# A change to a kernel

A Trainium2 kernel in Tile. Each change is traced through the code before it is run; then its result is given, and at the end why.

## The inputs

From the reference program:

~~~python
D_MODEL = 2048
BATCH = 1
SEQ = 256
DEPTH = 1
EPS = 1e-6
NEG = -1e30
Q_BLOCK = 128
MLA_HEADS = 8
MLA_Q_LORA = 512
MLA_KV_LORA = 256
MLA_NOPE = 128
MLA_ROPE = 64
MLA_V = 128
ROPE_THETA = 10000.0
NSA_HEADS = 16
NSA_GROUPS = 2
NSA_HPG = NSA_HEADS // NSA_GROUPS
NSA_DK = 64
CMP_LEN = 32
CMP_STRIDE = 16
CMP_HIDDEN = 128
SLC_LEN = 64
SLC_TOPK = 16
WINDOW = 512
FORCE_SCORE = 1e4
MIX_WIDTH = MLA_HEADS * MLA_V + NSA_HEADS * NSA_DK
IN_SIZES = (MLA_Q_LORA, MLA_KV_LORA, MLA_ROPE, NSA_HEADS * NSA_DK) + (NSA_GROUPS * NSA_DK,) * 6 + (3 * NSA_HEADS,)
IN_COLS = sum(IN_SIZES)
D_FF = -(-8 * D_MODEL // (3 * 256)) * 256
kernel_name = 'hybrid_mla_nsa_parallel_heads'
_drawn_inputs = setup_inputs
def setup_inputs(seed: int = 0) -> dict:
    key = jax.random.key(seed)
    ks = jax.random.split(key, 24)
    f32 = jnp.float32
    def nrm(k, shape, fan_in):
        return jax.random.normal(k, shape, f32) * (fan_in ** -0.5)
    def gain(k, shape):
        return 1.0 + 0.01 * jax.random.normal(k, shape, f32)
    L = DEPTH
    return {
        'x': jax.random.normal(ks[0], (BATCH, SEQ, D_MODEL), f32),
        'attn_norm_g': gain(ks[1], (L, D_MODEL)),
        'w_in': nrm(ks[2], (L, D_MODEL, IN_COLS), D_MODEL),
        'mla_q_norm_g': gain(ks[3], (L, MLA_Q_LORA)),
        'mla_kv_norm_g': gain(ks[4], (L, MLA_KV_LORA)),
        'w_uq': nrm(ks[5], (L, MLA_Q_LORA, MLA_HEADS * (MLA_NOPE + MLA_ROPE)), MLA_Q_LORA),
        'w_uk': nrm(ks[6], (L, MLA_KV_LORA, MLA_HEADS * MLA_NOPE), MLA_KV_LORA),
        'w_uv': nrm(ks[7], (L, MLA_KV_LORA, MLA_HEADS * MLA_V), MLA_KV_LORA),
        'cmp_pos_k': 0.1 * jax.random.normal(ks[8], (L, CMP_LEN, NSA_DK), f32),
        'cmp_pos_v': 0.1 * jax.random.normal(ks[9], (L, CMP_LEN, NSA_DK), f32),
        'w_cmp_k1': nrm(ks[10], (L, CMP_LEN * NSA_DK, CMP_HIDDEN), CMP_LEN * NSA_DK),
        'w_cmp_k2': nrm(ks[11], (L, CMP_HIDDEN, NSA_DK), CMP_HIDDEN),
        'w_cmp_v1': nrm(ks[12], (L, CMP_LEN * NSA_DK, CMP_HIDDEN), CMP_LEN * NSA_DK),
        'w_cmp_v2': nrm(ks[13], (L, CMP_HIDDEN, NSA_DK), CMP_HIDDEN),
        'w_o': nrm(ks[14], (L, MIX_WIDTH, D_MODEL), MIX_WIDTH),
        'ffn_norm_g': gain(ks[15], (L, D_MODEL)),
        'w_gate': nrm(ks[16], (L, D_MODEL, D_FF), D_MODEL),
        'w_up': nrm(ks[17], (L, D_MODEL, D_FF), D_MODEL),
        'w_down': nrm(ks[18], (L, D_FF, D_MODEL), D_FF),
        'final_norm_g': gain(ks[19], (D_MODEL,)),
    }
def setup_inputs(seed=0):
    import zlib
    import numpy as np
    out = dict(_drawn_inputs(seed))
    spreads = {}
    factors = {'attn_norm_g': 8.0,
     'mla_q_norm_g': 8.0,
     'mla_kv_norm_g': 8.0,
     'cmp_pos_k': 8.0,
     'ffn_norm_g': 30.265,
     'final_norm_g': 33.868,
     'cmp_pos_v': 8.0}
    for name, (base, spread) in spreads.items():
        noise = np.random.default_rng([zlib.crc32(name.encode()), seed]).standard_normal(out[name].shape)
        drawn = base * np.exp(spread * noise) if base else spread * noise
        out[name] = jnp.asarray(drawn.astype(out[name].dtype))
    for name, factor in factors.items():
        out[name] = (out[name] * factor).astype(out[name].dtype)
    return out
~~~

## The kernel

This version passes the check below.

~~~python
from contextlib import ExitStack
import numpy as np
import concourse.bass as bass
import concourse.tile as tile
from concourse import mybir
from concourse._compat import with_exitstack
F32 = mybir.dt.float32
F32R = mybir.dt.float32r
BF16 = mybir.dt.bfloat16
AF = mybir.ActivationFunctionType
ALU = mybir.AluOpType
AX = mybir.AxisListType
P = 128
S = 256
D = 2048
KD = D // P
FF = 5632
NF = FF // P
NFH = NF // 2
EPS = 1e-6
NEG = -1e30
C_Q, C_KV, C_KR, C_NQ = 0, 512, 768, 832
C_KC, C_VC, C_KS, C_VS, C_KW, C_VW, C_G = 1856, 1984, 2112, 2240, 2368, 2496, 2624
G1W = 880
KSW = 544
MLA_SCALE = 192.0 ** -0.5
NSA_SCALE = 0.125
def program():
    s = [("w", ("g1", k)) for k in range(KD)]
    def w(*keys):
        return [("w", k) for k in keys]
    def A(name, i):
        return [(name, i, 0), (name, i, 1)]
    s += [("rb0",)] + w(("q", 0, 0)) + [("gates",)] + w(("q", 0, 1), ("w1k", 0), ("q", 1, 0))
    s += [("rope_k",)] + w(("w1k", 1), ("q", 1, 1), ("w1v", 0), ("cq", 0, 0))
    s += [("ck",)] + w(("w1v", 1), ("cq", 0, 1))
    extra = [A("cq", 1), A("cq", 2), A("cq", 3), A("ckv", 0), A("ckv", 1), [("uk", 0)],
             [("uk", 1), ("uv", 0), ("uv", 1)], [("uq", 0), ("uq", 1), ("uq", 2)],
             [("woN", 0, 0), ("uq", 3), ("woN", 0, 1)]]
    after = {(0, 3): [("cv",)], (3, 0): [("ssq", "q")], (3, 3): [("rb", "q")],
             (5, 0): [("ssq", "kv")], (5, 1): [("rb", "kv")], (8, 0): [("rope", 0)], (8, 1): [("rope", 1)]}
    late = []
    for p in range(9):
        d = (A("q", p + 2) if p + 2 < 8 else []) + extra[p]
        if p < 8:
            s += [("qk", p, 0)]
        for i, k in enumerate(d):
            s += w(k)
            if i == 0 and p > 0:
                s += late + [("t", p - 1, 0)]
            if i == 1:
                if p < 8:
                    s += [("qk", p, 1)]
                if p > 0:
                    s += [("tc", p - 1)]
            if i == 2 and p > 0:
                s += [("pv", p - 1, 0), ("t", p - 1, 1)]
                late = [("pv", p - 1, 1), ("pvc", p - 1)]
            s += after.get((p, i), [])
    s += [("mqk", 0)]
    extra = [[("woN", 0, 2), ("woN", 0, 3)]]
    for dg in range(1, 4):
        extra += [([("uq", 3 + dg)] if dg < 3 else []) + [("woN", dg, 0), ("woN", dg, 1)],
                  [("woN", dg, 2), ("woN", dg, 3)]]
    for m in range(1, 8):
        d = extra[m - 1]
        s += w(d[0]) + (late if m == 1 else []) + [("mqk", m), ("mt", m - 1)] + w(*d[1:]) + [("mpv", m - 1)]
    s += w(("woM", 0, 0)) + [("mt", 7)] + w(("woM", 0, 1)) + [("mpv", 7)] + w(("woM", 0, 2), ("woM", 0, 3))
    for dg in range(1, 4):
        s += w(("woM", dg, 0), ("woM", dg, 1)) + [("tp", dg - 1)] + w(("woM", dg, 2), ("woM", dg, 3))
    for h in range(2):
        for f in range(h * NFH, (h + 1) * NFH):
            if f == 0:
                s += w(("gate", 0, 0), ("up", 0, 0)) + [("tp", 3)] + w(("gate", 1, 0), ("up", 1, 0))
                s += [("rb2",)] + w(("gate", 0, 1), ("up", 0, 1), ("gate", 1, 1), ("up", 1, 1))
            elif f > 1:
                s += w(*A("gate", f), *A("up", f))
        s += [("w", ("down", h, dg, j)) for dg in range(4) for j in range(NFH // 2)]
    return s
def plan():
    return [k[1] for k in program() if k[0] == "w"]
def width(key):
    return G1W if key[0] == "g1" else 1024
class Stream:
    DMA_AHEAD = 3
    SPLIT_AHEAD = 2
    def __init__(self, nc, pool, order, src):
        self.nc, self.pool, self.order, self.src = nc, pool, order, src
        self.raw, self.done = {}, {}
        self.nd = self.ns = self.nu = 0
        self.cuts = {0: (0, 368, G1W)}
        self.apart = {}
        self.share = 0
    def _dma(self, upto):
        while self.nd < min(upto, len(self.order)):
            i = self.nd
            w = width(self.order[i])
            t = self.pool.tile([P, 1024], F32, tag="wraw", name=f"wraw{i}", bufs=self.DMA_AHEAD)
            cut = self.cuts.get(i, (0, w))
            for c0, c1 in zip(cut, cut[1:]):
                self.nc.sync.dma_start(t[:, c0:c1], self.src(i)[:, c0:c1])
            self.raw[i] = t
            self.nd += 1
    def _split(self, upto):
        nc = self.nc
        while self.ns < min(upto, len(self.order)):
            i = self.ns
            self._dma(i + 1)
            raw = self.raw.pop(i)
            if self.order[i][0] in ("w1k", "w1v"):
                self.done[i] = raw
            else:
                w = width(self.order[i])
                if i in self.apart:
                    hi, lo = (self.apart[i].tile([P, 1024], F32R, name=f"w{n}{i}") for n in ("hi", "lo"))
                else:
                    hi, lo = (self.pool.tile([P, 1024], F32R, tag=f"w{n}", name=f"w{n}{i}", bufs=3)
                              for n in ("hi", "lo"))
                cut = self.cuts.get(i, (0, w))
                for c0, c1 in zip(cut, cut[1:]):
                    nc.scalar.copy(hi[:, c0:c1], raw[:, c0:c1])
                    c2 = c1 - self.share
                    nc.vector.tensor_sub(lo[:, c0:c2], raw[:, c0:c2], hi[:, c0:c2].bitcast(F32))
                    if c2 < c1:
                        nc.gpsimd.tensor_sub(lo[:, c2:c1], raw[:, c2:c1], hi[:, c2:c1].bitcast(F32))
                self.done[i] = (hi, lo)
            self.ns += 1
    def get(self, key):
        i = self.nu
        assert self.order[i] == key, (self.order[i], key)
        self.nu += 1
        self._dma(i + self.DMA_AHEAD)
        self._split(i + self.SPLIT_AHEAD)
        return self.done.pop(i)
@with_exitstack
def layer_kernel(ctx: ExitStack, tc: tile.TileContext, a: dict, out: bass.AP):
    nc = tc.nc
    order = plan()
    i_w = [i for i, k in enumerate(order) if k[0] != "g1"][0]
    def wsrc(i):
        return a["g1"][i] if i < i_w else a["w"][i - i_w]
    cp = ctx.enter_context(tc.tile_pool(name="consts", bufs=1))
    wp = ctx.enter_context(tc.tile_pool(name="weights", bufs=1))
    W = Stream(nc, wp, order, wsrc)
    gcols = cp.tile([P, 38], F32, name="gcols")
    identb = cp.tile([P, P], BF16, name="identb")
    maskb = cp.tile([P, 2, P], BF16, name="maskb")
    cst1 = cp.tile([P, 544], F32, name="cst1")
    ident, maskf, w2 = cst1[:, 0:128], cst1[:, 128:256], cst1[:, 256:384]
    VM = cst1[:, 384:448].rearrange("p (t h c) -> p t h c", t=2, h=2)
    VV = cst1[:, 448:512].rearrange("p (t h c) -> p t h c", t=2, h=2)
    posk, posv = cst1[:, 512:528], cst1[:, 528:544]
    cst2 = cp.tile([P, 640], F32, name="cst2")
    perm, cosT, sinT = cst2[:, 0:128], cst2[:, 128:384], cst2[:, 384:640]
    dummy = cp.tile([P, 2], F32, name="dummy")
    half = cp.tile([P, 2], F32, name="half")
    ones = cp.tile([P, 1], F32, name="ones")
    x = cp.tile([P, 2, D], F32, name="x")
    RB = cp.tile([P, S], F32, name="RB")
    RBq = cp.tile([P, S], F32, name="RBq")
    RBkv = cp.tile([P, S], F32, name="RBkv")
    rstd = cp.tile([P, 4, 2], F32, name="rstd")
    ssq = cp.tile([P, 2, 2, 4], F32, name="ssq")
    gates = cp.tile([P, 2, 48], F32, name="gates")
    oT = cp.tile([P, 16, 2, S], F32R, name="oT")
    nc.gpsimd.memset(half, -0.5)
    nc.gpsimd.memset(ones, 1.0)
    nc.sync.dma_start(gcols, a["gcols"])
    nc.scalar.activation(dummy, half, AF.Exp)
    def rms_rstd(dst, ss, n):
        nc.vector.tensor_scalar(dst, ss, 1.0 / n, EPS, op0=ALU.mult, op1=ALU.add)
        nc.gpsimd.tensor_tensor(dst, dst, half, op=ALU.pow)
    def bcast_rows(dst, col, ps):
        for t in range(2):
            nc.tensor.transpose(ps[:, t * P:(t + 1) * P], col[:, t:t + 1].to_broadcast([P, P]), ident)
        nc.scalar.copy(dst, ps[:, 0:S])
    def mmA(ps, hi, lo, act, start, stop):
        nc.tensor.matmul(ps[0:hi.shape[1], :], hi, act, start=start, stop=False)
        nc.tensor.matmul(ps[0:hi.shape[1], 0:S], lo, act[:, 0, :], start=False, stop=stop)
    def mm3(ps, hi, lo, act, start, stop):
        nc.tensor.matmul(ps, hi, act[:, 0, :], start=start, stop=False)
        nc.tensor.matmul(ps, hi, act[:, 1, :], start=False, stop=False)
        nc.tensor.matmul(ps, lo, act[:, 0, :], start=False, stop=stop)
    ps = ctx.enter_context(tc.tile_pool(name="ps", bufs=1, space=bass.MemoryType.PSUM))
    def bank(tag, name):
        return ps.tile([P, 512], F32, tag=tag, name=name, bufs=2 if tag in ("ds", "PT") else 1)
    def bank2(name):
        return ps.tile([P, 2, 512], F32, tag="S1", name=name)
    ctx.enter_context(tc.manual_schedule(engines={mybir.EngineType.PE}))
    steps = iter(program())
    att = ctx.enter_context(ExitStack())
    hp = ctx.enter_context(tc.tile_pool(name="hT", bufs=1))
    ap = att.enter_context(tc.tile_pool(name="att", bufs=1))
    def square_sum(t, i):
        sq = ap.tile([P, 512], F32, tag="scr", name="sq", bufs=3)
        nc.scalar.activation(sq, x[:, t, i * 512:(i + 1) * 512], AF.Square, accum_out=ssq[:, 0, t, i:i + 1])
    def evac(pt, rb, name, rows=P, tag="u"):
        u = ap.tile([P, S], F32, tag=tag, name=f"u_{name}", bufs=2 if tag == "u" else 1)
        nc.vector.tensor_mul(u[:rows], pt[:rows, 0:S], rb[:rows])
        return u
    def evac2(pt, rb, name):
        u = ap.tile([P, 2, S], F32, tag="scr", name=f"u_{name}", bufs=3)
        nc.vector.tensor_mul(u, pt.rearrange("p (a c) -> p a c", a=2), rb[:, None, :].to_broadcast([P, 2, S]))
        return u
    hT = hp.tile([P, KD, 2, S], F32R, tag="big", name="hT")
    KS = [ap.tile([P, KSW], F32R, name=f"KS{g}") for g in range(2)]
    KA = [ap.tile([P, KSW], F32R, name=f"KA{g}") for g in range(2)]
    ps_k = [bank("ds", "ps_kc"), bank("ds", "ps_vc"), bank("S0", "ps_krg")]
    s1 = bank2("ps_kskw")
    ps_k += [s1[:, 0, :], s1[:, 1, :]]
    ps_v = [bank("PT", "ps_v0"), bank("PT", "ps_v1")]
    cols = [(0, 128), (128, 256), (256, 368), (368, 496), (496, 624)]
    def after(dst):
        nc.gpsimd.tensor_copy(dst, lo[:, 0:1].bitcast(F32))
    xcs = {}
    for k in range(KD):
        if k in (0, 1, 6, 10):
            c0 = (k + 3) // 4 * 4 if k < 6 else k + 2
            t = xcs[c0] = ap.tile([P, 4, S], F32, tag="xt", name=f"xt{c0}", bufs=2)
            if k == 0:
                nc.sync.dma_start(t[:, 0:1, :], a["xT"][:, 0:1, :])
                W._dma(1)
                nc.sync.dma_start(t[:, 1:4, :], a["xT"][:, 1:4, :])
            else:
                after(t[:, 0, 0:1])
                nc.sync.dma_start(t, a["xT"][:, c0:c0 + 4, :])
        xc = xcs[k - k % 4]
        if k == 3:
            after(cst1[:, 0:1])
            nc.sync.dma_start(cst1, a["c1"])
        if k in (5, 7, 9, 11):
            i = (k - 5) // 2
            t, xs = i // 2, slice(i % 2 * 1024, i % 2 * 1024 + 1024)
            after(x[:, t, xs.start:xs.start + 1])
            nc.sync.dma_start(x[:, t, xs], a["x"][:, t, xs])
        if k == 13:
            after(cst2[:, 0:1])
            nc.sync.dma_start(cst2, a["c2"])
        if k == 14:
            nc.vector.tensor_copy(identb, ident)
            nc.vector.tensor_copy(maskb, maskf[:, None, :].to_broadcast([P, 2, P]))
            for g in range(2):
                nc.gpsimd.dma_start(KA[g][64:70, :], a["augk"])
            for t in range(2):
                for i in range(4):
                    square_sum(t, i)
            nc.vector.tensor_reduce(ssq[:, 1, :, 0], ssq[:, 0, :, :], axis=AX.X, op=ALU.add)
            rms_rstd(rstd[:, 0, :], ssq[:, 1, :, 0], D)
        nc.scalar.activation(hT[:, k, 0, :], xc[:, k % 4, :], AF.Copy, scale=gcols[:, k:k + 1])
        nc.vector.scalar_tensor_tensor(hT[:, k, 1, :], xc[:, k % 4, :], gcols[:, k:k + 1],
                                       hT[:, k, 0, :].bitcast(F32), op0=ALU.mult, op1=ALU.subtract)
        assert next(steps) == ("w", ("g1", k))
        hi, lo = W.get(("g1", k))
        st, sp = k == 0, k == KD - 1
        for pt, (c0, c1) in zip(ps_k, cols):
            mm3(pt[0:c1 - c0, 0:S], hi[:, c0:c1], lo[:, c0:c1], hT[:, k], st, sp)
        for t in range(2):
            h_, l_ = hT[:, k, 0, t * P:(t + 1) * P], hT[:, k, 1, t * P:(t + 1) * P]
            nc.tensor.matmul(ps_v[t][:, 0:S], h_, hi[:, 624:880], start=st, stop=False)
            nc.tensor.matmul(ps_v[t][:, 0:S], h_, lo[:, 624:880], start=False, stop=False)
            nc.tensor.matmul(ps_v[t][:, 0:S], l_, hi[:, 624:880], start=False, stop=sp)
    assert next(steps) == ("rb0",)
    bcast_rows(RB, rstd[:, 0, :], bank("O", "ps_rb"))
    kc = evac(ps_k[0], RB, "kc")
    vc = evac(ps_k[1], RB, "vc")
    krg = evac(ps_k[2], RB, "krg", rows=112, tag="krg")
    def blocks_of(src, pos, name):
        t = ap.tile([P, 768], F32, tag="e", name=f"bl_{name}", bufs=4)
        bl = t[:, 0:512].rearrange("p (j g c) -> p j g c", j=16, g=2)
        k2 = t[:, 512:768].rearrange("p (g m) -> p g m", g=2)
        nc.gpsimd.memset(t[:, 0:512], 0.0)
        for g in range(2):
            for l in range(2):
                nc.scalar.copy(k2[64 * l:64 * l + 64, g, :], src[64 * g:64 * g + 64, l:S:2])
        for g in range(2):
            for j in (0, 8):
                nc.gpsimd.tensor_tensor(bl[:, j:j + 8, g, 0:15],
                                        k2[:, g, j:j + 120].rearrange("p (c l) -> p l c", l=8),
                                        pos[:, j:j + 8, None].to_broadcast([P, 8, 15]), op=ALU.add)
        return bl
    def put_keys(u, off, name):
        khi = ap.tile([P, S], F32R, tag="scr", name=f"kh_{name}", bufs=3)
        nc.scalar.copy(khi, u)
        kv = [t.rearrange("p (a c) -> p a c", a=2)[:, :, off:off + P] for t in KS]
        ka = [t.rearrange("p (a c) -> p a c", a=2)[:, :, off:off + P] for t in KA]
        for g in range(2):
            r = slice(64 * g, 64 * g + 64)
            hv = khi[r].bitcast(F32).rearrange("p (a c) -> p a c", a=2)
            uv = u[r].rearrange("p (a c) -> p a c", a=2)
            nc.vector.tensor_copy(kv[g][0:64], hv)
            nc.scalar.copy(kv[g][64:128], hv)
            nc.vector.tensor_sub(ka[g][0:64], uv, hv)
    bl = {"k": blocks_of(kc, posk, "k"), "v": blocks_of(vc, posv, "v")}
    put_keys(evac(ps_k[3], RB, "ks"), 0, "ks")
    put_keys(evac(ps_k[4], RB, "kw"), P, "kw")
    V = ap.tile([P, 2, 4, 2, 64], F32R, name="V")
    for t in range(2):
        vf = ap.tile([P, S], F32, tag="u", name=f"vf{t}", bufs=2)
        nc.vector.tensor_scalar(vf, ps_v[t][:, 0:S], rstd[:, 0, t:t + 1], None, op0=ALU.mult)
        vf4 = vf.rearrange("p (b c) -> p b c", b=4)
        nc.scalar.copy(V[:, t, :, 0, :], vf4)
        nc.vector.tensor_sub(V[:, t, :, 1, :], vf4, V[:, t, :, 0, :].bitcast(F32))
    def do_gates():
        gp = bank("S0", "ps_g")
        for t in range(2):
            nc.tensor.transpose(gp[:, t * P:t * P + 112], krg[0:112, t * P:(t + 1) * P], ident[0:112, 0:112])
        nc.scalar.activation(gates, gp[:, 0:S].rearrange("p (t c) -> p t c", t=2)[:, :, 64:112], AF.Exp, scale=-1.0)
        nc.vector.tensor_scalar(gates, gates, 1.0, None, op0=ALU.add)
        nc.vector.reciprocal(gates, gates)
        gc = gates[:, :, 0:48:3]
        nc.vector.tensor_mul(gc, gc, VV[:, :, 0, :])
    VCS = [ap.tile([80, 2, 64], F32R, name=f"VCS{g}") for g in range(2)]
    PCT = ap.tile([80, 512], F32R, name="PCT")
    PCE = [ap.tile([P, 2, 2, 80], F32R, name=f"PCE{i}") for i in range(2)]
    for t in VCS + PCE:
        nc.gpsimd.memset(t.bitcast(F32), 0.0)
    st = {}
    def compress_hidden(which, j, w):
        if j == 0:
            st["h" + which] = bank("PT" if which == "k" else "O", f"ps_h{which}")
        for jj in range(8):
            nc.tensor.matmul(st["h" + which][:, 0:32], w[:, jj * P:(jj + 1) * P], bl[which][:, 8 * j + jj, :, :],
                             start=j == 0 and jj == 0, stop=j == 1 and jj == 7)
        if j == 1:
            e = ap.tile([P, 32], F32, tag="he", name=f"he{which}")
            hs = ap.tile([P, 32], F32, tag="hs" + which, name=f"hs{which}")
            hid = st["h" + which][:, 0:32]
            nc.scalar.activation(e, hid, AF.Exp, scale=-1.0)
            nc.vector.tensor_scalar(e, e, 1.0, None, op0=ALU.add)
            nc.vector.reciprocal(e, e)
            nc.vector.tensor_mul(hs, hid, e)
            st["hs" + which] = hs
    def compress_keys():
        o = st["hk"][:, 256:512]
        nc.tensor.matmul(o[0:64, 0:32], w2[:, 0:64], st["hsk"], start=True, stop=True)
        for g in range(2):
            src = o[0:64, 16 * g:16 * g + 16]
            nc.scalar.copy(KS[g][0:64, 256:272], src)
            nc.scalar.copy(KS[g][64:128, 256:272], src)
            nc.vector.tensor_sub(KA[g][0:64, 256:272], src, KS[g][0:64, 256:272].bitcast(F32))
    def compress_values():
        o = st["hv"][:, 256:512]
        for g in range(2):
            nc.tensor.matmul(o[0:16, 64 * g:64 * g + 64], st["hsv"][:, 16 * g:16 * g + 16], w2[:, 64:128],
                             start=True, stop=True)
        for g in range(2):
            src = o[0:16, 64 * g:64 * g + 64]
            for r in (0, 64):
                nc.scalar.copy(VCS[g][r:r + 16, 0, :], src)
            nc.vector.tensor_sub(VCS[g][32:48, 0, :], src, VCS[g][0:16, 0, :].bitcast(F32))
    def nsa_q(p, pt):
        qs = ap.tile([P, 2, S], F32R, tag="qs", name=f"qs{p}", bufs=2)
        qa = ap.tile([P, 2, S], F32R, tag="qa", name=f"qa{p}", bufs=2)
        nc.gpsimd.dma_start(qa[64:70], a["augq"][:, 2 * p:2 * p + 2, :])
        u = evac(pt, RB, f"q{p}")
        nc.scalar.copy(qs[0:64, 0, :], u[0:64])
        nc.scalar.copy(qs[64:128, 1, :], u[64:128])
        nc.vector.tensor_sub(qs[64:128, 0, :], u[0:64], qs[0:64, 0, :].bitcast(F32))
        nc.vector.tensor_sub(qs[0:64, 1, :], u[64:128], qs[64:128, 1, :].bitcast(F32))
        nc.gpsimd.tensor_copy(qa[0:64, 0, :], qs[0:64, 0, :].bitcast(F32))
        nc.scalar.copy(qa[0:64, 1, :], qs[64:128, 1, :].bitcast(F32))
        st["q", p] = qs, qa
    def nsa_scores(p, hh):
        g, h = p // 4, 2 * p + hh
        qs, qa = st["q", p]
        if hh == 0:
            st["sc", p] = ap.tile([P, 2, 2, 16], F32, tag="sc", name=f"sc{p}", bufs=2)
        sc = st["sc", p]
        s0 = bank("S0", f"s0_{h}")
        s1 = bank2(f"s1_{h}")
        q0, q1 = slice(0, P), slice(P, S)
        nc.tensor.matmul(s0[:, 0:272], qs[:, hh, q0], KS[g][:, 0:272], start=True, stop=False)
        nc.tensor.matmul(s0[:, 0:272], qa[0:70, hh, q0], KA[g][0:70, 0:272], start=False, stop=False)
        nc.tensor.matmul(s0[:, 0:256], identb, maskb, start=False, stop=True)
        nc.tensor.matmul(s1[:, 0, 0:272], qs[:, hh, q1], KS[g][:, 0:272], start=True, stop=False)
        nc.tensor.matmul(s1[:, 0, 0:272], qa[0:70, hh, q1], KA[g][0:70, 0:272], start=False, stop=True)
        nc.tensor.matmul(s1[:, 1, 0:256], qs[:, hh, q1], KS[g][:, 272:528], start=True, stop=False)
        nc.tensor.matmul(s1[:, 1, 0:256], qa[0:70, hh, q1], KA[g][0:70, 272:528], start=False, stop=False)
        nc.tensor.matmul(s1[:, 1, 0:256], identb, maskb, start=False, stop=True)
        nm = ap.tile([P, 2, 2], F32, tag="nm", name=f"nm{h}", bufs=2)
        ls = ap.tile([P, 2, 2], F32, tag="ls", name=f"ls{h}", bufs=2)
        v0 = s0[:, 0:256].rearrange("p (r k) -> p r k", r=2)
        v1 = s1[:, :, 0:256].rearrange("p b (r k) -> p r b k", r=2)
        nc.vector.tensor_reduce(nm[:, 0, :], v0, axis=AX.X, op=ALU.max)
        nc.vector.tensor_reduce(nm[:, 1, :], v1, axis=AX.XY, op=ALU.max)
        nc.vector.tensor_scalar(nm, nm, -NSA_SCALE, None, op0=ALU.mult)
        nc.vector.tensor_add(sc[:, 0, hh, :], s0[:, 256:272], VM[:, 0, 0, :])
        nc.vector.tensor_add(sc[:, 1, hh, :], s1[:, 0, 256:272], VM[:, 1, 0, :])
        e = ap.tile([P, 768], F32, tag="e", name=f"e{h}", bufs=4)
        for r in range(2):
            nc.scalar.activation(e[:, r * P:(r + 1) * P], v0[:, r, :], AF.Exp, bias=nm[:, 0, r:r + 1],
                                 scale=NSA_SCALE, accum_out=ls[:, 0, r:r + 1])
        for r in range(2):
            ev = e[:, S + r * S:S + (r + 1) * S].rearrange("p (b k) -> p b k", b=2)
            nc.scalar.activation(ev, v1[:, r, :, :], AF.Exp, bias=nm[:, 1, r:r + 1],
                                 scale=NSA_SCALE, accum_out=ls[:, 1, r:r + 1])
        nc.vector.reciprocal(ls, ls)
        nc.vector.tensor_mul(ls, ls, gates[:, :, 3 * h + 1:3 * h + 3])
        for r in range(2):
            w = e[:, r * P:(r + 1) * P]
            nc.scalar.activation(w, w, AF.Copy, scale=ls[:, 0, r:r + 1])
            w = e[:, S + r * S:S + (r + 1) * S]
            nc.vector.tensor_scalar(w, w, ls[:, 1, r:r + 1], None, op0=ALU.mult)
        st["e", p, hh] = e
        if hh == 1:
            mc = ap.tile([P, 2, 2], F32, tag="mc", name=f"mc{p}", bufs=2)
            lc = ap.tile([P, 2, 2], F32, tag="lc", name=f"lc{p}", bufs=2)
            nc.vector.tensor_reduce(mc, sc, axis=AX.X, op=ALU.max)
            nc.vector.tensor_tensor(sc, sc, mc[:, :, :, None].to_broadcast([P, 2, 2, 16]), op=ALU.subtract)
            nc.scalar.activation(sc, sc, AF.Exp, scale=NSA_SCALE)
            nc.vector.tensor_reduce(lc, sc, axis=AX.X, op=ALU.add)
            nc.vector.reciprocal(lc, lc)
            nc.vector.tensor_mul(lc, lc, gates[:, :, 6 * p:6 * p + 6:3])
            nc.vector.tensor_tensor(sc, sc, lc[:, :, :, None].to_broadcast([P, 2, 2, 16]), op=ALU.mult)
            q = PCE[p % 2]
            nc.scalar.copy(q[:, :, :, 0:16], sc)
            hv = q[:, :, :, 0:16].bitcast(F32)
            nc.gpsimd.tensor_copy(q[:, :, :, 32:48], hv)
            nc.gpsimd.tensor_sub(q[:, :, :, 64:80], sc, hv)
    def nsa_transpose(p, r):
        ph = ap.tile([P, 2, 384], F32R, tag="ph", name=f"ph{p}_{r}", bufs=2)
        pl = ap.tile([P, 2, 384], F32R, tag="pl", name=f"pl{p}_{r}", bufs=2)
        for hh in range(2):
            pt = bank("PT", f"pt{p}_{r}_{hh}")
            e = st["e", p, hh]
            for i, c in enumerate((r * P, S + r * S, S + r * S + P)):
                nc.tensor.transpose(pt[:, i * P:(i + 1) * P], e[:, c:c + P], ident)
            nc.scalar.copy(ph[:, hh, :], pt[:, 0:384])
            nc.vector.tensor_sub(pl[:, hh, :], pt[:, 0:384], ph[:, hh, :].bitcast(F32))
        st["pt", p, r] = ph, pl
    def nsa_pv(p, r):
        g = p // 4
        if r == 0:
            st["o"] = ps.tile([P, 2, S], F32, tag="O", name=f"o{p}")
        o = st["o"]
        ph, pl = st["pt", p, r]
        for c in range(2):
            v = V[:, c, 2 * r + g].rearrange("p a d -> p (a d)")
            cs = slice(0, S) if c == 0 else slice(S, 384)
            oo = o if c == 0 else o[:, :, P:S]
            nc.tensor.matmul(oo, v, ph[:, :, cs], start=r == 0 and c == 0, stop=False)
            nc.tensor.matmul(oo, v, pl[:, :, cs], start=False, stop=False)
    def cmp_transpose(p):
        sc = PCE[p % 2].bitcast(F32)
        pc = bank("O", f"pc{p}")
        for hh in range(2):
            for t in range(2):
                nc.tensor.transpose(pc[0:80, hh * S + t * P:hh * S + (t + 1) * P], sc[:, t, hh, :], ident)
        nc.scalar.copy(PCT, pc[0:80, :])
    def cmp_pv(p):
        g, o = p // 4, st["o"]
        nc.tensor.matmul(o, VCS[g].rearrange("p a d -> p (a d)"), PCT.rearrange("p (a c) -> p a c", a=2),
                         start=False, stop=True)
        u = ap.tile([P, S], F32, tag="u", name=f"uo{p}", bufs=2)
        nc.scalar.copy(u[0:64], o[64:128, 0, :])
        nc.scalar.copy(u[64:128], o[0:64, 1, :])
        for hh in range(2):
            rr = slice(64 * hh, 64 * hh + 64)
            nc.vector.tensor_add(u[rr], o[rr, hh, :], u[rr])
        split(oT[:, 8 + p, 0, :], oT[:, 8 + p, 1, :], u)
    cqT = ap.tile([P, 4, 2, S], F32R, name="cqT")
    ckvT = ap.tile([P, 2, 2, S], F32R, tag="xt", name="ckvT", bufs=2)
    sqs = ap.tile([P, 2, S], F32, tag="xt", name="sqs", bufs=2)
    KRH = ap.tile([P, S], F32R, name="KRH")
    KRL = ap.tile([P, S], F32R, name="KRL")
    QR = oT[:, 4:8]
    def split(dh, dl, u, eng=nc.vector):
        nc.scalar.copy(dh, u)
        eng.tensor_sub(dl, u, dh.bitcast(F32))
    def latent(pt, dst, i, gi, name):
        u = evac(pt, RB, name)
        g = gcols[:, gi:gi + 1]
        if i == 0:
            nc.scalar.activation(sqs[:, 0, :], u, AF.Square)
        else:
            nc.scalar.activation(sqs[:, 1, :], u, AF.Square)
            nc.gpsimd.tensor_add(sqs[:, 0, :], sqs[:, 0, :], sqs[:, 1, :])
        nc.scalar.activation(dst[:, i, 0, :], u, AF.Copy, scale=g)
        nc.vector.scalar_tensor_tensor(dst[:, i, 1, :], u, g, dst[:, i, 0, :].bitcast(F32),
                                       op0=ALU.mult, op1=ALU.subtract)
    def latent_sum(name):
        which, n = (1, 512) if name == "q" else (2, 256)
        sp = bank("ds", f"ps_ss{name}")
        for t in range(2):
            nc.tensor.matmul(sp[:, t:t + 1], sqs[:, 0, t * P:(t + 1) * P], ones, start=True, stop=True)
        rms_rstd(rstd[:, which, :], sp[:, 0:2], n)
    def latent_rows(name):
        which, rb = (1, RBq) if name == "q" else (2, RBkv)
        bcast_rows(rb, rstd[:, which, :], bank("ds", f"ps_rb{name}"))
    def rope_key():
        rp = bank("S0", "ps_ropek")
        nc.tensor.matmul(rp[0:64, 0:S], perm[0:64, 0:64], krg[0:64], start=True, stop=True)
        t = ap.tile([P, S], F32, tag="u", name="rt_k", bufs=2)
        nc.vector.tensor_mul(t[0:64], rp[0:64, 0:S], sinT[0:64])
        nc.gpsimd.tensor_mul(krg[0:64], krg[0:64], cosT[0:64])
        nc.gpsimd.tensor_add(t[0:64], krg[0:64], t[0:64])
        split(KRH[0:64], KRL[0:64], t[0:64])
        nc.scalar.copy(KRH[64:128], KRH[0:64].bitcast(F32))
        nc.vector.tensor_copy(KRL[64:128], KRL[0:64].bitcast(F32))
    def rope_queries(j):
        u = st["qr", j]
        if j == 0:
            st["rope"] = bank2("ps_ropeq")
        rp = st["rope"][:, j, :]
        nc.tensor.matmul(rp, perm, u.rearrange("p a c -> p (a c)"), start=True, stop=True)
        rp = rp.rearrange("p (a c) -> p a c", a=2)
        b = [P, 2, S]
        nc.vector.tensor_mul(rp, rp, sinT[:, None, :].to_broadcast(b))
        nc.gpsimd.tensor_mul(u, u, cosT[:, None, :].to_broadcast(b))
        nc.vector.tensor_add(u, rp, u)
        q = QR[:, 2 * j:2 * j + 2]
        nc.scalar.copy(q[0:64, :, 0, :], u[0:64])
        nc.scalar.copy(q[64:128, :, 1, :], u[64:128])
        nc.vector.tensor_sub(q[64:128, :, 0, :], u[0:64], q[0:64, :, 0, :].bitcast(F32))
        nc.vector.tensor_sub(q[0:64, :, 1, :], u[64:128], q[64:128, :, 1, :].bitcast(F32))
    def mla_scores(m):
        hh, qn, qr = m % 2, st["qn", m], QR[:, m // 2]
        sb = bank("S0", f"ms_{m}")
        hr = slice(64 * hh, 64 * hh + 64)
        for t, sv in ((0, sb[:, 0:P]), (1, sb[:, P:384])):
            q_ = slice(t * P, (t + 1) * P)
            n = (t + 1) * P
            nc.tensor.matmul(sv, qn[:, 0, q_], KN[:, m, 0, 0:n], start=True, stop=False)
            nc.tensor.matmul(sv, qn[:, 0, q_], KN[:, m, 1, 0:n], start=False, stop=False)
            nc.tensor.matmul(sv, qn[:, 1, q_], KN[:, m, 0, 0:n], start=False, stop=False)
            nc.tensor.matmul(sv, qr[:, hh, q_], KRH[:, 0:n], start=False, stop=False)
            nc.tensor.matmul(sv, qr[hr, hh, q_], KRL[hr, 0:n], start=False, stop=False)
            nc.tensor.matmul(sv[:, n - P:n], identb, maskb[:, 0, :], start=False, stop=True)
        nm = ap.tile([P, 2, 2], F32, tag="nm", name=f"mnm{m}", bufs=2)
        ls = ap.tile([P, 2, 2], F32, tag="ls", name=f"mls{m}", bufs=2)
        nc.vector.tensor_reduce(nm[:, 0, 0:1], sb[:, 0:P], axis=AX.X, op=ALU.max)
        nc.vector.tensor_reduce(nm[:, 0, 1:2], sb[:, P:384], axis=AX.X, op=ALU.max)
        nc.vector.tensor_scalar(nm[:, 0, :], nm[:, 0, :], -MLA_SCALE, None, op0=ALU.mult)
        e = ap.tile([P, 768], F32, tag="e", name=f"me{m}", bufs=4)
        for t, c in ((0, slice(0, P)), (1, slice(P, 384))):
            nc.scalar.activation(e[:, c], sb[:, c], AF.Exp, bias=nm[:, 0, t:t + 1], scale=MLA_SCALE,
                                 accum_out=ls[:, 0, t:t + 1])
        nc.vector.reciprocal(ls[:, 0, :], ls[:, 0, :])
        for t, c in ((0, slice(0, P)), (1, slice(P, 384))):
            nc.vector.tensor_scalar(e[:, c], e[:, c], ls[:, 0, t:t + 1], None, op0=ALU.mult)
        st["me", m] = e
    def mla_transpose(m):
        e = st["me", m]
        pt = bank("PT", f"mpt{m}")
        for i in range(3):
            nc.tensor.transpose(pt[:, i * P:(i + 1) * P], e[:, i * P:(i + 1) * P], ident)
        ph = ap.tile([P, 2, 384], F32R, tag="ph", name=f"mph{m}", bufs=2)
        pl = ap.tile([P, 2, 384], F32R, tag="pl", name=f"mpl{m}", bufs=2)
        split(ph[:, 0, :], pl[:, 0, :], pt[:, 0:384])
        st["mp", m] = ph, pl
    def mla_pv(m):
        ph, pl = st["mp", m]
        o = ps.tile([P, 2, S], F32, tag="O", name=f"mo{m}")
        mc = slice(m * P, (m + 1) * P)
        for c in range(2):
            cs = slice(0, S) if c == 0 else slice(S, 384)
            oo = o[:, 0, :] if c == 0 else o[:, 0, P:S]
            nc.tensor.matmul(oo, VMM[:, c, 0, mc], ph[:, 0, cs], start=c == 0, stop=False)
            nc.tensor.matmul(oo, VMM[:, c, 1, mc], ph[:, 0, cs], start=False, stop=False)
            nc.tensor.matmul(oo, VMM[:, c, 0, mc], pl[:, 0, cs], start=False, stop=c == 1)
        split(oT[:, m, 0, :], oT[:, m, 1, :], o[:, 0, :])
    def transpose_x(dg):
        for k2 in range(2):
            tp = bank("S0" if k2 == 0 else "O", f"tp{dg}_{k2}")
            for kk in range(2):
                k = 4 * dg + 2 * k2 + kk
                for t in range(2):
                    nc.tensor.transpose(tp[:, kk * S + t * P:kk * S + (t + 1) * P], x[:, t, k * P:(k + 1) * P], ident)
            for kk in range(2):
                k = 4 * dg + 2 * k2 + kk
                g = gcols[:, 16 + k:17 + k]
                src = tp[:, kk * S:(kk + 1) * S]
                nc.scalar.activation(h2T[:, k, 0, :], src, AF.Copy, scale=g)
                nc.vector.scalar_tensor_tensor(h2T[:, k, 1, :], src, g, h2T[:, k, 0, :].bitcast(F32),
                                               op0=ALU.mult, op1=ALU.subtract)
    def w_in_block(key, w):
        name, i, j = key
        hi, lo = w
        if j == 0:
            st["in"] = bank("O" if (name, i) == ("q", 0) else "ds", f"ps_{name}{i}")
        for kk in range(8):
            k, c = 8 * j + kk, slice(kk * P, (kk + 1) * P)
            mm3(st["in"][:, 0:S], hi[:, c], lo[:, c], hT[:, k], k == 0, k == KD - 1)
        if j == 1:
            if name == "q":
                nsa_q(i, st["in"])
            elif name == "cq":
                latent(st["in"], cqT, i, 32 + i, f"cq{i}")
            else:
                latent(st["in"], ckvT, i, 36 + i, f"ckv{i}")
    def w_uk(j, w):
        hi, lo = w
        for i in range(2):
            m = 4 * j + 2 * i
            pt = bank("ds", f"ps_kn{m}")
            for b in range(2):
                for k in range(2):
                    c = slice((4 * i + 2 * b + k) * P, (4 * i + 2 * b + k + 1) * P)
                    mm3(pt[:, b * S:(b + 1) * S], hi[:, c], lo[:, c], ckvT[:, k], k == 0, k == 1)
            u = evac2(pt, RBkv, f"kn{m}")
            split(KN[:, m:m + 2, 0, :], KN[:, m:m + 2, 1, :], u, nc.gpsimd)
    def w_uv(j, w):
        hi, lo = w
        for t in range(2):
            pt = bank("ds", f"ps_mv{j}{t}")
            for k in range(2):
                h_, l_ = ckvT[:, k, 0, t * P:(t + 1) * P], ckvT[:, k, 1, t * P:(t + 1) * P]
                wh, wl = hi[:, k * 512:(k + 1) * 512], lo[:, k * 512:(k + 1) * 512]
                nc.tensor.matmul(pt, h_, wh, start=k == 0, stop=False)
                nc.tensor.matmul(pt, h_, wl, start=False, stop=False)
                nc.tensor.matmul(pt, l_, wh, start=False, stop=k == 1)
            vf = ap.tile([P, 512], F32, tag="scr", name=f"mvf{j}{t}", bufs=3)
            cs = slice(j * 512, (j + 1) * 512)
            nc.scalar.activation(vf, pt, AF.Copy, scale=rstd[:, 2, t:t + 1])
            split(VMM[:, t, 0, cs], VMM[:, t, 1, cs], vf, nc.gpsimd)
    def w_uq(j, w):
        hi, lo = w
        pt = bank("ds" if j < 3 else "S0" if j == 3 else "PT", f"ps_uq{j}")
        for b in range(2):
            for k in range(4):
                c = slice((4 * b + k) * P, (4 * b + k + 1) * P)
                mm3(pt[:, b * S:(b + 1) * S], hi[:, c], lo[:, c], cqT[:, k], k == 0, k == 3)
        u = evac2(pt, RBq, f"uq{j}")
        if j < 2:
            st["qr", j] = u
        else:
            for b in range(2):
                m = 2 * (j - 2) + b
                qn = ap.tile([P, 2, S], F32R, tag="qa" if b else "qs", name=f"qn{m}", bufs=2)
                split(qn[:, 0, :], qn[:, 1, :], u[:, b, :])
                st["qn", m] = qn
    def w_o(key, w):
        name, dg, j = key
        hi, lo = w
        c0 = 2 * j + (8 if name == "woN" else 0)
        if j == 0:
            if dg % 2 == 0:
                st["wo"] = [bank("ds", f"{name}{dg}_{t}") for t in range(2)]
            else:
                b = bank2(f"{name}{dg}")
                st["wo"] = [b[:, 0, :], b[:, 1, :]]
        pts = st["wo"]
        for k in range(2):
            wh, wl = hi[:, k * 512:(k + 1) * 512], lo[:, k * 512:(k + 1) * 512]
            for t in range(2):
                h_, l_ = oT[:, c0 + k, 0, t * P:(t + 1) * P], oT[:, c0 + k, 1, t * P:(t + 1) * P]
                first, last = j == 0 and k == 0, j == 3 and k == 1
                nc.tensor.matmul(pts[t], h_, wh, start=first, stop=False)
                nc.tensor.matmul(pts[t], h_, wl, start=False, stop=False)
                nc.tensor.matmul(pts[t], l_, wh, start=False, stop=last)
        if j == 3:
            for t in range(2):
                xs = x[:, t, dg * 512:(dg + 1) * 512]
                nc.vector.tensor_add(xs, xs, pts[t])
            if name == "woM":
                for t in range(2):
                    square_sum(t, dg)
    KN = VMM = h2T = None
    W.share = 256
    for step in steps:
        op, args = step[0], step[1:]
        if op == "w":
            key = args[0]
            n = key[0]
            if n == "gate":
                break
            if n == "uk" and KN is None:
                big = hp.tile([P, KD, 2, S], F32R, tag="big", name="kn_v")
                KN = big[:, 0:8]
                VMM = big[:, 8:16].rearrange("p (t s a) h c -> p t s (a h c)", t=2, s=2)
            if n == "woM" and h2T is None:
                h2T = hp.tile([P, KD, 2, S], F32R, tag="big", name="h2T")
            w = W.get(key)
            if n in ("q", "cq", "ckv"):
                w_in_block(key, w)
            elif n in ("w1k", "w1v"):
                compress_hidden(n[2], key[1], w)
            elif n in ("woN", "woM"):
                w_o(key, w)
            else:
                {"uk": w_uk, "uv": w_uv, "uq": w_uq}[n](key[1], w)
        else:
            {"gates": do_gates, "rope_k": rope_key, "ck": compress_keys, "cv": compress_values,
             "ssq": latent_sum, "rb": latent_rows, "rope": rope_queries, "qk": nsa_scores, "t": nsa_transpose,
             "pv": nsa_pv, "tc": cmp_transpose, "pvc": cmp_pv, "mqk": mla_scores, "mt": mla_transpose,
             "mpv": mla_pv, "tp": transpose_x}[op](*args)
    def gate_up(key, w):
        n, f, j = key
        hi, lo = w
        if j == 0:
            st[n, f] = bank("ds" if n == "gate" else "PT", f"{n}{f}")
        for kk in range(8):
            k, c = 8 * j + kk, slice(kk * P, (kk + 1) * P)
            mmA(st[n, f], hi[:, c], lo[:, c], h2T[:, k], k == 0, k == KD - 1)
    W.share = 0
    while step[0] == "w":
        gate_up(step[1], W.get(step[1]))
        step = next(steps)
    transpose_x(*step[1:])
    nc.vector.tensor_reduce(ssq[:, 1, :, 0], ssq[:, 0, :, :], axis=AX.X, op=ALU.add)
    rms_rstd(rstd[:, 3, :], ssq[:, 1, :, 0], D)
    att.close()
    fp = ctx.enter_context(tc.tile_pool(name="ffn", bufs=1))
    aT = fp.tile([P, NFH, 2, S], F32R, name="aT")
    gfin = fp.tile([P, D], F32, name="gfin")
    nc.gpsimd.dma_start(gfin, a["gfin"])
    W.apart = {len(order) - 2: fp, len(order) - 1: fp}
    def next_weights(*key):
        assert next(steps) == ("w", key)
        return W.get(key)
    def activate(h, f):
        t2 = fp.tile([P, 2, S], F32, tag="t2", name=f"t2_{h}_{f}", bufs=2)
        u = fp.tile([P, 2, S], F32, tag="gu", name=f"u_{h}_{f}", bufs=2)
        sl = fp.tile([P, S], F32, tag="sl", name=f"sl_{h}_{f}", bufs=2)
        for b, n in enumerate(("gate", "up")):
            pt = st[n, h * NFH + f]
            nc.scalar.copy(t2[:, b, :], pt[:, S:])
            nc.vector.tensor_add(t2[:, b, :], pt[:, 0:S], t2[:, b, :])
        nc.gpsimd.tensor_mul(u, t2, RB[:, None, :].to_broadcast([P, 2, S]))
        nc.scalar.activation(sl, u[:, 0, :], AF.Silu)
        nc.vector.tensor_mul(u[:, 1, :], sl, u[:, 1, :])
        split(aT[:, f, 0, :], aT[:, f, 1, :], u[:, 1, :])
    for h in range(2):
        done = 0
        while done < NFH:
            step = next(steps)
            if step[0] == "rb2":
                bcast_rows(RB, rstd[:, 3, :], bank2("ps_rb2")[:, 0, :])
                continue
            n, f, j = step[1]
            gate_up(step[1], W.get(step[1]))
            if (n, j) == ("up", 1):
                activate(h, f - h * NFH)
                done += 1
        for dg in range(4):
            if dg % 2 == 0:
                dn = bank2(f"dn{h}_{dg}")
                pts = [dn[:, 0, :], dn[:, 1, :]]
            else:
                pts = [bank("S0", f"dn{h}_{dg}_0"), bank("O", f"dn{h}_{dg}_1")]
            last = h == 1 and dg == 3
            ntile = NFH // 2
            def down(t, j, w):
                hi, lo = w
                for k in range(2):
                    f = 2 * j + k
                    wh, wl = hi[:, k * 512:(k + 1) * 512], lo[:, k * 512:(k + 1) * 512]
                    h_, l_ = aT[:, f, 0, t * P:(t + 1) * P], aT[:, f, 1, t * P:(t + 1) * P]
                    nc.tensor.matmul(pts[t], h_, wh, start=f == 0, stop=False)
                    nc.tensor.matmul(pts[t], h_, wl, start=False, stop=False)
                    nc.tensor.matmul(pts[t], l_, wh, start=False, stop=f == NFH - 1)
            held = []
            for j in range(ntile):
                w = next_weights("down", h, dg, j)
                down(0, j, w)
                if last and j >= ntile - 4:
                    held.append((j, w))
                else:
                    down(1, j, w)
            for t in range(2):
                if t == 1:
                    for j, w in held:
                        down(1, j, w)
                xs = x[:, t, dg * 512:(dg + 1) * 512]
                nc.vector.tensor_add(xs, xs, pts[t])
                if h == 0:
                    continue
                sq = fp.tile([P, 512], F32, tag="sq", name=f"fsq{dg}{t}", bufs=2)
                nc.scalar.activation(sq, xs, AF.Square, accum_out=ssq[:, 0, t, dg:dg + 1])
                if not last:
                    nc.gpsimd.tensor_mul(xs, xs, gfin[:, dg * 512:(dg + 1) * 512])
                    continue
                r = rstd[:, 0, t:t + 1]
                nc.vector.tensor_reduce(ssq[:, 1, t, 1:2], ssq[:, 0, t, :], axis=AX.X, op=ALU.add)
                nc.vector.tensor_scalar(r, ssq[:, 1, t, 1:2], 1.0 / D, EPS, op0=ALU.mult, op1=ALU.add)
                nc.gpsimd.tensor_tensor(r, r, half[:, 0:1], op=ALU.pow)
                for c0, c1 in ((0, 512), (512, 1024), (1024, 1536), (1536, 2048)):
                    xv = x[:, t, c0:c1]
                    if c0 == 1536:
                        nc.vector.scalar_tensor_tensor(xv, xv, r, gfin[:, c0:c1], op0=ALU.mult, op1=ALU.mult)
                    elif c0 == 512:
                        nc.scalar.activation(xv, xv, AF.Copy, scale=r)
                    else:
                        nc.vector.tensor_scalar(xv, xv, r, None, op0=ALU.mult)
                    nc.sync.dma_start(out[0, t * P:(t + 1) * P, c0:c1], xv)
def _chunks(w, k0, k1, c0, c1):
    return w[k0 * P:k1 * P, c0:c1].reshape(k1 - k0, P, c1 - c0).transpose(1, 0, 2).reshape(P, -1)
def _pack(inp):
    w_in, w_o = inp["w_in"][0], inp["w_o"][0]
    g1 = np.concatenate([w_in[:, C_KC:C_KC + 128], w_in[:, C_VC:C_VC + 128], w_in[:, C_KR:C_KR + 64],
                         w_in[:, C_G:C_G + 48], w_in[:, C_KS:C_KS + 128], w_in[:, C_KW:C_KW + 128],
                         w_in[:, C_VS:C_VS + 128], w_in[:, C_VW:C_VW + 128]], axis=1).reshape(KD, P, G1W)
    uq = inp["w_uq"][0].reshape(512, 8, 192)
    uqs = [uq[:, 2 * j:2 * j + 2, 128:].reshape(512, 128) for j in range(4)] + [uq[:, m, :128] for m in range(8)]
    uk, uv = inp["w_uk"][0], inp["w_uv"][0]
    w1 = {n: inp["w_cmp_" + n + "1"][0].reshape(16, P, P).transpose(1, 0, 2).reshape(P, 2048) for n in "kv"}
    order = [k for k in plan() if k[0] != "g1"]
    w = np.empty((len(order), P, 1024), np.float32)
    base = {"q": C_NQ, "cq": C_Q, "ckv": C_KV}
    for i, k in enumerate(order):
        n = k[0]
        if n in base:
            c = base[n] + k[1] * P
            w[i] = _chunks(w_in, 8 * k[2], 8 * k[2] + 8, c, c + P)
        elif n in ("w1k", "w1v"):
            w[i] = w1[n[2]][:, k[1] * 1024:(k[1] + 1) * 1024]
        elif n == "uk":
            w[i] = np.concatenate([_chunks(uk, 0, 2, m * P, (m + 1) * P) for m in range(4 * k[1], 4 * k[1] + 4)], 1)
        elif n == "uv":
            w[i] = _chunks(uv, 0, 2, 512 * k[1], 512 * k[1] + 512)
        elif n == "uq":
            w[i] = np.concatenate([_chunks(uqs[b], 0, 4, 0, P) for b in (2 * k[1], 2 * k[1] + 1)], 1)
        elif n == "woN":
            w[i] = _chunks(w_o, 8 + 2 * k[2], 10 + 2 * k[2], 512 * k[1], 512 * k[1] + 512)
        elif n == "woM":
            w[i] = _chunks(w_o, 2 * k[2], 2 * k[2] + 2, 512 * k[1], 512 * k[1] + 512)
        elif n in ("gate", "up"):
            w[i] = _chunks(inp["w_" + n][0], 8 * k[2], 8 * k[2] + 8, k[1] * P, (k[1] + 1) * P)
        elif n == "down":
            r = k[1] * NFH + 2 * k[3]
            w[i] = _chunks(inp["w_down"][0], r, r + 2, 512 * k[2], 512 * k[2] + 512)
        else:
            raise ValueError(k)
    return g1, w
def _round12(v):
    m, e = np.frexp(v.astype(np.float64))
    return np.ldexp(np.rint(m * 4096.0) / 4096.0, e)
def _constants():
    t = np.arange(S)
    c = {"ident": np.eye(P, dtype=np.float32)}
    pm = np.zeros((P, P), np.float32)
    for m in range(P):
        pm[(m // 64) * 64 + (m + 32) % 64, m] = 1.0
    c["perm"] = pm
    qi, ki = np.meshgrid(np.arange(P), np.arange(P), indexing="ij")
    c["maskf"] = np.where(ki <= qi, 0.0, NEG).astype(np.float32)
    inv = np.float32(10000.0) ** (-np.arange(0, 64, 2, dtype=np.float32) / np.float32(64))
    ang = t.astype(np.float32)[:, None] * inv[None, :]
    co, si = np.cos(ang).T.astype(np.float32), np.sin(ang).T.astype(np.float32)
    c["cosT"] = np.concatenate([co] * 4, 0)
    c["sinT"] = np.concatenate([-si, si] * 2, 0)
    ce = 16 * np.arange(16) + 31
    valid = (ce[None, :] <= t[:, None]) & (np.arange(16) < 15)[None, :]
    vm = np.where(valid, 0.0, NEG)
    vm[:, 15] = -3e38
    def tok(v):
        v = v.astype(np.float32).reshape(2, P, 1, 16).transpose(1, 0, 2, 3)
        return np.ascontiguousarray(np.broadcast_to(v, (P, 2, 2, 16)))
    c["VM"], c["VV"] = tok(vm), tok(np.broadcast_to(valid.any(1)[:, None], (S, 16)))
    pos = np.zeros(KSW)
    pos[0:128] = pos[128:256] = np.arange(128)
    pos[256:272] = ce
    pos[272:400] = pos[400:528] = np.arange(128, 256)
    one = np.ones(KSW)
    c["augk"] = np.stack([pos, one, one, pos, one, one]).astype(np.float32)
    slope = (np.float32(2.0) ** (np.float32(-8.0) * np.arange(1, 17, dtype=np.float32) / np.float32(16)))
    slope = 8.0 * slope.astype(np.float64)
    sh = _round12(slope)
    sl = slope - sh
    rows = []
    for s_ in (sh, sl):
        st = -s_[:, None] * t[None, :]
        sth = _round12(st)
        rows += [np.broadcast_to(s_[:, None], (16, S)), sth, st - sth]
    c["augq"] = np.stack(rows).astype(np.float32)
    return c
def kernel(**inputs):
    import concourse.bacc as _bacc
    import concourse.tile as _tile
    from concourse.bass_utils import run_bass_kernel_spmd as _run
    inp = {k: np.asarray(v) for k, v in inputs.items()}
    arr = _constants()
    arr["g1"], arr["w"] = _pack(inp)
    x0 = inp["x"][0]
    arr["xT"] = x0.T.reshape(KD, P, S).transpose(1, 0, 2)
    arr["x"] = x0.reshape(2, P, D).transpose(1, 0, 2)
    arr["gcols"] = np.concatenate([inp[n][0].reshape(-1, P).T for n in
                                   ("attn_norm_g", "ffn_norm_g", "mla_q_norm_g", "mla_kv_norm_g")], 1)
    for n in "kv":
        arr["pos" + n] = inp["cmp_pos_" + n][0].reshape(16, P).T
    arr["w2"] = np.concatenate([inp["w_cmp_k2"][0], inp["w_cmp_v2"][0]], 1)
    arr["gfin"] = np.broadcast_to(inp["final_norm_g"][None, :], (P, D))
    pv = [np.ascontiguousarray(arr.pop(n)).reshape(P, -1) for n in
          ("ident", "maskf", "w2", "VM", "VV", "posk", "posv", "perm", "cosT", "sinT")]
    arr["c1"], arr["c2"] = np.concatenate(pv[:7], 1), np.concatenate(pv[7:], 1)
    arr = {k: np.ascontiguousarray(v) for k, v in arr.items()}
    nc = _bacc.Bacc("TRN2", target_bir_lowering=False, num_devices=1)
    aps = {k: nc.dram_tensor(f"in_{k}_dram", v.shape, mybir.dt.from_np(v.dtype), kind="ExternalInput").ap()
           for k, v in arr.items()}
    out = nc.dram_tensor("out_0_dram", (1, S, D), mybir.dt.from_np(np.dtype("float32")), kind="ExternalOutput").ap()
    with _tile.TileContext(nc, schedule_with_timeline_sim=True) as tc:
        layer_kernel(tc, aps, out)
    r = _run(nc, [{f"in_{k}_dram": v for k, v in arr.items()}], core_ids=[0])
    return r.results[0]["out_0_dram"]
~~~

## The check

Each version is built for the chip and then run in the instruction-level simulator with its race detector on. The run must end, and the outputs must be finite and agree with the reference within bounds. A version can fail by a data race, a semaphore race, a deadlock, NaN or inf, wrong values, a read of memory that it has not written, or a refusal by the build. The simulator fills memory that was never written with NaN and refuses most reads of bytes that still belong to an earlier tile. Tile gives a tile its slot at its first write; tiles of one tag take their slots in the order in which the code first writes them, while other ready work may be reordered; a deadlock over slots is found when the kernel is built.

## Change 1, to the kernel above

~~~diff
--- before.py
+++ after.py
@@ -35,8 +35,8 @@
     s += [("rope_k",)] + w(("w1k", 1), ("q", 1, 1), ("w1v", 0), ("cq", 0, 0))
     s += [("ck",)] + w(("w1v", 1), ("cq", 0, 1))
     extra = [A("cq", 1), A("cq", 2), A("cq", 3), A("ckv", 0), A("ckv", 1), [("uk", 0)],
-             [("uk", 1), ("uv", 0), ("uv", 1)], [("uq", 0), ("uq", 1), ("uq", 2)],
-             [("woN", 0, 0), ("uq", 3), ("woN", 0, 1)]]
+             [("uk", 1), ("uv", 0), ("uq", 2), ("uv", 1)], [("uq", 0), ("uq", 1), ("uq", 3)],
+             [("woN", 0, 0), ("woN", 0, 1), ("woN", 0, 2)]]
     after = {(0, 3): [("cv",)], (3, 0): [("ssq", "q")], (3, 3): [("rb", "q")],
              (5, 0): [("ssq", "kv")], (5, 1): [("rb", "kv")], (8, 0): [("rope", 0)], (8, 1): [("rope", 1)]}
     late = []
@@ -58,14 +58,12 @@
                 late = [("pv", p - 1, 1), ("pvc", p - 1)]
             s += after.get((p, i), [])
     s += [("mqk", 0)]
-    extra = [[("woN", 0, 2), ("woN", 0, 3)]]
-    for dg in range(1, 4):
-        extra += [([("uq", 3 + dg)] if dg < 3 else []) + [("woN", dg, 0), ("woN", dg, 1)],
-                  [("woN", dg, 2), ("woN", dg, 3)]]
+    wo = [("woN", dg, j) for dg in range(4) for j in range(4)][3:] + [("woM", 0, j) for j in range(4)]
     for m in range(1, 8):
-        d = extra[m - 1]
+        d = ([("uq", 3 + m // 2)] if m in (2, 4) else []) + wo[:2]
+        wo = wo[2:]
         s += w(d[0]) + (late if m == 1 else []) + [("mqk", m), ("mt", m - 1)] + w(*d[1:]) + [("mpv", m - 1)]
-    s += w(("woM", 0, 0)) + [("mt", 7)] + w(("woM", 0, 1)) + [("mpv", 7)] + w(("woM", 0, 2), ("woM", 0, 3))
+    s += w(wo[0]) + [("mt", 7)] + w(wo[1]) + [("mpv", 7)] + w(wo[2])
     for dg in range(1, 4):
         s += w(("woM", dg, 0), ("woM", dg, 1)) + [("tp", dg - 1)] + w(("woM", dg, 2), ("woM", dg, 3))
     for h in range(2):
@@ -598,7 +596,7 @@
                     c = slice((4 * i + 2 * b + k) * P, (4 * i + 2 * b + k + 1) * P)
                     mm3(pt[:, b * S:(b + 1) * S], hi[:, c], lo[:, c], ckvT[:, k], k == 0, k == 1)
             u = evac2(pt, RBkv, f"kn{m}")
-            split(KN[:, m:m + 2, 0, :], KN[:, m:m + 2, 1, :], u, nc.gpsimd)
+            split(KN[:, m:m + 2, 0, :], KN[:, m:m + 2, 1, :], u, nc.vector if i else nc.gpsimd)
     def w_uv(j, w):
         hi, lo = w
         for t in range(2):
@@ -612,10 +610,10 @@
             vf = ap.tile([P, 512], F32, tag="scr", name=f"mvf{j}{t}", bufs=3)
             cs = slice(j * 512, (j + 1) * 512)
             nc.scalar.activation(vf, pt, AF.Copy, scale=rstd[:, 2, t:t + 1])
-            split(VMM[:, t, 0, cs], VMM[:, t, 1, cs], vf, nc.gpsimd)
+            split(VMM[:, t, 0, cs], VMM[:, t, 1, cs], vf, nc.vector if t else nc.gpsimd)
     def w_uq(j, w):
         hi, lo = w
-        pt = bank("ds" if j < 3 else "S0" if j == 3 else "PT", f"ps_uq{j}")
+        pt = bank("ds" if j < 4 else "PT", f"ps_uq{j}")
         for b in range(2):
             for k in range(4):
                 c = slice((4 * b + k) * P, (4 * b + k + 1) * P)
~~~

### Trace

1. Hunks in the diff's order.
 - `extra` in `program()`: ("uq", 2) moves into p=6, ("uq", 3) into p=7, and p=8 becomes woN 0 0, 0 1, 0 2. It touches tags ds, scr, qs, qa and the `oT` columns read.
 - The loop over m: `wo` is one flat list taken two at a time, uq 4 and uq 5 stay at m=2 and m=4, and woM 0 0 can fall inside the loop.
 - The tail after the loop: three woM steps, with mt 7 and mpv 7 between them.
 - `w_uk`: the subtraction engine is VectorE for i=1.
 - `w_uv`: the subtraction engine is VectorE for t=1.
 - `w_uq`: the bank for j=3 moves from S0 to ds.

2. Does the weight list stay complete? `_pack`, `plan()` and `Stream.get` all derive from `program()`, so a reorder moves the packed data with it. uq 2 is at p=6, uq 0, 1, 3 at p=7, uq 4 at m=2 (3+1), uq 5 at m=4 (3+2). For woN, 16 keys: three at p=8 and 13 in `wo`, which with four woM keys gives 17. Seven trips take 14, leaving woM 0 1, 0 2, 0 3 for `wo[0]`, `wo[1]`, `wo[2]`. Every key appears once.

3. uq 2 at p=6. The order is qk(6,0), uk 1, late and t(5,0), uv 0, qk(6,1), tc 5, uq 2, pv(5,0), t(5,1), uv 1. Its inputs are `cqT` (filled by p=2) and `RBq` (the ("rb","q") step after (3,3)). It writes qn0 into tag qs and qn1 into qa, two slots each, following q6 and q7. The slot of q6 is needed; its last reads are in qk(6,1), which comes earlier on the PE. No cycle arises, and q7 keeps its slot.

4. uq 3 at p=7. The order is qk(7,0), uq 0, late and t(6,0), uq 1, qk(7,1), tc 6, uq 3. qn2 and qn3 take the slots of q7, last read in qk(7,1), which is earlier. Tag scr has three slots: u of uq 0 and uq 1 are held for rope, and u of uq 3 takes the third once mvf11 is split, with none of those waiting on the PE's later work. The next scr tile is u of uq 4, after rope 0 and rope 1 at p=8.

5. Bank of uq 3: `bank("ds" if j < 4 else "PT", ...)`. At p=7 the ds users are uq 0, uq 1 and uq 3, each freed by its `evac2`. `st["wo"]` claims both ds slots only at woN 0 0 in p=8, so uq 3 does not meet a held accumulator.

6. Engine choice: `split(..., nc.vector if i else nc.gpsimd)` calls `tensor_sub` on SBUF operands of full partitions (u, KN or VMM). VectorE may read and write SBUF, so the operands are legal; Tile supplies the waits.

7. The woN reads against their producers. In `w_o`, `c0 = 2 * j + (8 if name == "woN" else 0)` and k runs over 0 and 1, so woN(dg, j) reads `oT` columns 8+2j and 9+2j, that is, the outputs of pairs p=2j and 2j+1. The writer is `cmp_pv`: `split(oT[:, 8 + p, 0, :], oT[:, 8 + p, 1, :], u)`, step ("pvc", p).
 - At p=8: woN 0 0 (pairs 0, 1); then late, which is pv(6,1), pvc 6, and t(7,0); woN 0 1 (pairs 2, 3); tc 7; woN 0 2 (pairs 4, 5, pvc 5 having run in late at p=7); pv(7,0), t(7,1). These three are fed.
 - At p=8, i=2, `late = [("pv", p - 1, 1), ("pvc", p - 1)]` becomes pv(7,1), pvc 7, not yet emitted when the p loop ends.

8. First trip of the m loop. `wo` starts at index 3, so m=1 gives d = [woN 0 3, woN 1 0]. The line is `s += w(d[0]) + (late if m == 1 else []) + [("mqk", m), ("mt", m - 1)] + w(*d[1:])`. The emitted order is woN 0 3, pv(7,1), pvc 7, mqk 1, mt 0, woN 1 0. In the old order d[0] was woN 0 2 and woN 0 3 sat in d[1:], after pvc 7. Now woN 0 3 has c0 = 14 and reads `oT[:, 14]` (pvc 6, done) and `oT[:, 15]` (pair 7), whose writer pvc 7 comes after it.

9. Could anything else have filled `oT[:, 15]`? `oT` is allocated once in `consts` and has no memset. `QR = oT[:, 4:8]` covers columns 4 to 7 only; `mla_pv` writes columns m = 0 to 7; `cmp_pv` writes 8+p, and 15 only at p=7. No line writes column 15 before woN 0 3.

10. Could Tile put the write first? The dependencies follow the traced program: the matmul's read of column 15 is traced before the copy and subtraction that write it, so the edge is write-after-read. PE order is also fixed by `manual_schedule`, and pvc 7's own matmul is later on that engine. The read therefore happens on bytes never written, on every schedule. The matmul `nc.tensor.matmul(pts[t], h_, wh, ...)` at k=1 would take NaN into the ds accumulators and, through `tensor_add`, into `x`.

11. Remaining places. woM 0 0 falls at m=7 after mt 6 and reads `oT` columns 0 and 1, written by mpv 0 and 1. The tail is woM 0 1, mt 7, woM 0 2 (columns 4, 5), mpv 7, woM 0 3 (columns 6, 7), so column 7 is written first. h2T is named early, at woM 0 0 while KN and VMM are live, but it gets its slot at its first write in tp 0, after mpv 7. Accumulators alternate ds and S1 by dg, with woN 3 on S1 and woM 0 on ds, so none is claimed while held.

12. Weighing: slots, banks and engines close. The one fault is certain: woN 0 3 consumes `oT[:, 15]` before ("pvc", 7) has written it. The forecast is a read of never-written memory as the first failure; the NaN that would follow in the output is its consequence.

Verdict before the run: it reads memory that it has not written, or goes out of bounds (chance of passing: 3 in 100).

### Result

The version read memory that it had not written, or went out of bounds.

~~~text
RuntimeError: Attempt to read data for sbuf tensor oT_76 (id: 21) accessed memory that's uninitialized
~~~

## Trying a fix

Step 8 found it: `oT_76` is the tile `oT`, whose column 15 woN 0 3 reads ahead of ("pvc", 7). The repair must emit `late` before `w(d[0])` at m=1; the flat `wo` list and the moved uq steps stay. Other woN and woM reads follow their writers.

~~~diff
--- before.py
+++ after.py
@@ -63,5 +63,5 @@
         d = ([("uq", 3 + m // 2)] if m in (2, 4) else []) + wo[:2]
         wo = wo[2:]
-        s += w(d[0]) + (late if m == 1 else []) + [("mqk", m), ("mt", m - 1)] + w(*d[1:]) + [("mpv", m - 1)]
+        s += (late if m == 1 else []) + w(d[0]) + [("mqk", m), ("mt", m - 1)] + w(*d[1:]) + [("mpv", m - 1)]
     s += w(wo[0]) + [("mt", 7)] + w(wo[1]) + [("mpv", 7)] + w(wo[2])
     for dg in range(1, 4):
~~~

pv(7,1) and pvc 7 now precede woN 0 3, so column 15 is written before its read. Their inputs come from t(7,1) and tc 7 at p=8; tag O is free again before mpv 0, and the ds pair stays held by woN 0 as before. The weight order is unchanged. The risk left is a fault in the moved uq steps that the first failure hid; slots and banks recount without a cycle. Chance of passing: 90 in 100.

The patched version passed the check.

The pass confirms that emitting `late` ahead of `w(d[0])` at m=1 is enough; the patched version was not run on a chip. The patch cures the fault. It gives up woN 0 3 as PE work between mqk 0 and pv(7,1). Placing woN 0 3 after mt 0, beside woN 1 0, would also put it after pvc 7. No run tested the moved uq steps or the engine choices alone.

## Why change 1 failed

The message reports the read of unwritten bytes in `oT`; the deciding rule is Tile's: dependencies follow traced order, so a read traced first cannot wait for a write traced later.

Before the change these lines were protected because `d[0]` at m=1 was woN 0 2, and woN 0 3 followed `late`.

A chip would be harmed (not run): by the code, the matmuls would multiply whatever those bytes held by the weights, `tensor_add` would add the products to `x`, and pair 7's output would be lost from columns 0 to 511.

The trace in hindsight. Step 8 decided it, by emitting the first trip of the m loop and recomputing `c0 = 14`; steps 9 and 10 closed the escapes, namely another writer of the column and a reordering that would put the write first.

The first result settles the doubt in step 10, that the read could be served after the write. It comes from the simulator, so the build had ended; a deadlock over slots is found at the build, so the readings of steps 3 to 5 that no slot cycle arises already held there. It does not show that the values computed by the moved steps are right. The patched version keeps uq 2 at p=6 and uq 3 on ds at p=7, so its pass agrees with those readings and with the engine choice of step 6, all taken together.

To carry over. When a change shifts steps in a list that fixes the trace order, recompute for each moved reader the columns it takes, and find the step that writes each one earlier in the new list. Look first at writers carried over a loop boundary in a deferred list such as `late`.
